# A change to a kernel

A Trainium2 kernel in Tile. Each change is traced through the code before it is run; then its result is given, and at the end why.

## The inputs

From the reference program:

~~~python
D_MODEL = 1024
BATCH = 1
SEQ = 128
DEPTH = 2
DEC_BATCH = 1
DEC_SEQ = 512
PAST_LEN = 128
GRID_W = 64
D_MIX = D_MODEL
LRU_W = D_MIX // 2
LRU_BLOCKS = 8
LRU_BW = LRU_W // LRU_BLOCKS
LRU_CONV = 4
LRU_C = 8.0
NA_HEADS = 4
NA_HD = 64
NA_W = NA_HEADS * NA_HD
NA_ROWS = 8
NA_COLS = 16
DF_HEADS = 4
DF_HD = 32
DF_VD = 2 * DF_HD
DF_QK_W = DF_HEADS * 2 * DF_HD
DF_V_W = DF_HEADS * DF_VD
D_IN = 2 * LRU_W + 3 * NA_W + 2 * DF_QK_W + DF_V_W
D_CAT = LRU_W + NA_W + DF_V_W
D_FF = 2816
FFN_CONV = 3
QBLOCK = 128
ROPE_BASE = 10000.0
EPS = 1e-6
NEG_INF = -1e30
N_MOD = 6
kernel_name = "hybrid_diffusion_prefix_trunk_step"
~~~

The reference program's inputs, by name, type and shape:

~~~text
x_prompt: float32 [1, 128, 1024]
x_sample: float32 [1, 512, 1024]
state_lru: float32 [1, 2, 2, 512]
cache_na_k: float32 [1, 2, 4, 128, 64]
cache_na_v: float32 [1, 2, 4, 128, 64]
cache_df_k: float32 [1, 2, 4, 2, 128, 32]
cache_df_v: float32 [1, 2, 4, 128, 64]
c: float32 [1, 1024]
c_ctx: float32 [1024]
ada_w: float32 [2, 1024, 6144]
ada_b: float32 [2, 6144]
norm_mix: float32 [2, 1024]
norm_ffn: float32 [2, 1024]
w_in: float32 [2, 1024, 2560]
lru_conv_w: float32 [2, 4, 512]
lru_conv_b: float32 [2, 512]
lru_wa: float32 [2, 2, 8, 64, 64]
lru_ba: float32 [2, 2, 512]
lru_wx: float32 [2, 2, 8, 64, 64]
lru_bx: float32 [2, 2, 512]
lru_lambda: float32 [2, 2, 512]
na_q_norm: float32 [2, 64]
na_k_norm: float32 [2, 64]
na_rpb: float32 [2, 4, 15, 31]
df_q_norm: float32 [2, 32]
df_k_norm: float32 [2, 32]
df_lambda: float32 [2, 4, 32]
df_subln: float32 [2, 64]
w_out: float32 [2, 1024, 1024]
ffn_up: float32 [2, 1024, 5632]
ffn_conv_w: float32 [2, 3, 5632]
ffn_conv_b: float32 [2, 5632]
ffn_down: float32 [2, 2816, 1024]
~~~

## The kernel

This version passes the check below. Parts that the changes do not touch are left out, as marked.

~~~python
import math
from contextlib import ExitStack, contextmanager
import numpy as np
import concourse.bass as bass
import concourse.tile as tile
from concourse import mybir
from concourse._compat import with_exitstack
F32 = mybir.dt.float32
FR = mybir.dt.float32r
I32 = mybir.dt.int32
AF = mybir.ActivationFunctionType
OP = mybir.AluOpType
AX = mybir.AxisListType
P = 128
D = 1024
KD = D // P
TP = 128
TS = 512
T = TP + TS
NT = T // P
HALF = ((0, 256), (256, 640))
SEG = ((0, 128, 1), (128, 640, 0))
HSEG = (((0, 128, 1), (128, 256, 0)), ((256, 640, 0),))
DEPTH = 2
D_IN = 2560
FF = 2816
EPS = 1e-6
NEG = -1e30
V_ADAB, V_NMIX, V_NFFN, V_CW, V_CB, V_BA, V_BX, V_LAM, V_ST = 0, 48, 56, 64, 80, 84, 92, 100, 108
V_SUB, V_GQ, V_GK, V_R1 = 116, 117, 118, 119
V_W0, V_W1, V_W2, V_FB, V_N = 119, 163, 207, 251, 295
C_ID, C_COS, C_SIN, C_MASK, C_N = 0, 128, 256, 384, 480
KOFF = (0, 8, 24, 32)
KTYPE = (0, 1, 1, 2)
def shape_constants():
# ... lines 36 to 50 left out
    for ty, (q0, k0) in enumerate(((0, 0), (16, 8), (48, 32))):
# ... lines 52 to 54 left out
    return c
def dram(ap, off, dims):
    return bass.AP(tensor=ap.tensor, offset=ap.offset + off, ap=[list(d) for d in dims])
@with_exitstack
def trunk_kernel(ctx: ExitStack, tc: tile.TileContext, A, O):
    nc = tc.nc
    PS = bass.MemoryType.PSUM
    const = ctx.enter_context(tc.tile_pool(name="const", bufs=1))
    tiny = ctx.enter_context(tc.tile_pool(name="tiny", bufs=4))
    gen = ctx.enter_context(tc.tile_pool(name="gen", bufs=8))
    rawp = ctx.enter_context(tc.tile_pool(name="rawp", bufs=2))
    ring = ctx.enter_context(tc.tile_pool(name="ring", bufs=4))
    hpool = ctx.enter_context(tc.tile_pool(name="hpool", bufs=1))
    xpool = ctx.enter_context(tc.tile_pool(name="xpool", bufs=1))
    scratch = ctx.enter_context(tc.tile_pool(name="scratch", bufs=1, space=bass.MemoryType.DRAM))
    ps_m = ctx.enter_context(tc.tile_pool(name="ps_m", bufs=3, space=PS))
    ps_s = ctx.enter_context(tc.tile_pool(name="ps_s", bufs=2, space=PS))
    ps_t = ctx.enter_context(tc.tile_pool(name="ps_t", bufs=2, space=PS))
    ps_a = ctx.enter_context(tc.tile_pool(name="ps_a", bufs=1, space=PS))
    def g_tile(w=T, dt=F32, name="g"):
        t = gen.tile([P, T], dt, tag="g", name=name)
        return t if w == T else t[:, :w]
    def pT_tile(w):
        return gen.tile([P, T], F32, tag="pT", name="pT", bufs=2)[:, :w]
    def raw_tile(name="raw"):
        return rawp.tile([P, 2048], F32, tag="raw", name=name)
    def m_tile():
        return ps_m.tile([P, 512], F32, tag="m", name="m")
    def o_tile():
        return ps_a.tile([P, 512], F32, tag="ada", name="o")
    def t_tile():
        return ps_t.tile([P, 512], F32, tag="t", name="t")
    def s_tile():
        return ps_s.tile([P, 512], F32, tag="s", name="s")
    def copy(eng, out, in_):
        if eng == "a":
            nc.scalar.activation(out, in_, AF.Copy)
        elif eng == "v":
            nc.vector.tensor_copy(out, in_)
        else:
            nc.gpsimd.tensor_copy(out, in_)
    def sub(out, a, b, eng=None):
        (eng or nc.vector).tensor_tensor(out, a, b, op=OP.subtract)
    def rsqrt(v, n, name="rs"):
        yi = tiny.tile([P, n], I32, tag=f"yi{n}", name=name, bufs=2)
        nc.vector.tensor_scalar(yi, v.bitcast(I32), -0.5, float(0x5F3759DF), op0=OP.mult, op1=OP.add)
        y = yi.bitcast(F32)
        w = tiny.tile([P, n], F32, tag=f"yw{n}", name=name + "w", bufs=2)
        for _ in range(3):
            nc.vector.scalar_tensor_tensor(w, y, -0.5, y, op0=OP.mult, op1=OP.mult)
            nc.vector.tensor_tensor(w, w, v, op=OP.mult)
            nc.vector.scalar_tensor_tensor(y, w, 1.5, y, op0=OP.add, op1=OP.mult)
        return y
    cst = const.tile([P, C_N], F32, name="cst")
    nc.sync.dma_start(cst, A["consts"])
    ident = cst[:, C_ID:C_ID + P]
    ones = const.tile([P, P], F32, name="ones")
    nc.vector.memset(ones, 1.0)
    vec = [const.tile([P, V_N], F32, name=f"vec{l}") for l in range(DEPTH)]
    cT = const.tile([P, KD, 32], F32, name="cT")
    mod = [const.tile([P, 48, 2], F32, name=f"mod{l}") for l in range(DEPTH)]
    scl = [const.tile([P, 2, KD, 2], F32, name=f"scl{l}") for l in range(DEPTH)]
    csp = const.tile([P, 2, 16], F32, name="csp")
    nlam = const.tile([P, DEPTH], F32, name="nlam")
    rope = [[None, None] for l in range(DEPTH)]
    gna = const.tile([P, DEPTH, 64], F32, name="gna")
    gdf = const.tile([P, DEPTH, 2, 32], F32, name="gdf")
    xt = xpool.tile([P, KD, T], F32, tag="xt", name="xt")
    xd = scratch.tile([DEPTH, P, KD, T], F32, name="xd")
    ssqt = const.tile([P, T], F32, name="ssq")
    ssq = [ssqt[:, lo:hi] for lo, hi in HALF]
    nstate = const.tile([P, DEPTH, 2, 4], F32, name="nstate")
    cin = g_tile(P, name="cin")
    nc.sync.dma_start(cin[0:8], dram(A["c"], 0, ((128, 8), (1, 128))))
    nc.sync.dma_start(cin[8:16], dram(A["c_ctx"], 0, ((128, 8), (1, 128))))
    h = [hpool.tile([P, KD, T], FR, tag=f"h{i}", name=f"pre{i}").bitcast(F32).rearrange("p k t -> p (k t)")
         for i in range(2)]
    xin = [h[0][:, t * D:t * D + D] for t in range(NT)]
    for t in range(NT):
        src = A["x_prompt"] if t == 0 else A["x_sample"]
        nc.sync.dma_start(xin[t], dram(src, max(t - 1, 0) * P * D, ((D, P), (1, D))))
    def rows_in(l, groups, at0):
        row = g_tile(P, name="vr")
        top = 0
        for at, src, off, n in groups:
            if n > 0:
                nc.sync.dma_start(row[at - at0:at - at0 + n], dram(A[src], off, ((128, n), (1, 128))))
            else:
                n = 1
                for h in range(2):
                    nc.sync.dma_start(row[at - at0:at - at0 + 1, h * 64:h * 64 + 64],
                                      dram(A[src], off, ((64, 1), (1, 64))))
            top = at - at0 + n
        return row, top, at0
    def rows_out(l, rows):
        row, n, at = rows
        pt = s_tile()
        nc.tensor.transpose(pt[:, :n], row[:n, :], ident[:n, :n])
        copy("v", vec[l][:, at:at + n], pt[:, :n])
    def vecs_a(l):
        return [rows_in(l, ((V_ADAB, "ada_b", l * 6144, 48), (V_NMIX, "norm_mix", l * D, 8),
                            (V_NFFN, "norm_ffn", l * D, 8)), 0)]
    def vecs_b(l):
        return [rows_in(l, ((V_CW, "lru_conv_w", l * 2048, 16), (V_CB, "lru_conv_b", l * 512, 4),
                            (V_BA, "lru_ba", l * 1024, 8), (V_BX, "lru_bx", l * 1024, 8),
                            (V_LAM, "lru_lambda", l * 1024, 8), (V_ST, "state_lru", l * 1024, 8),
                            (V_SUB, "df_subln", l * 64, 0), (V_GQ, "na_q_norm", l * 64, 0),
                            (V_GK, "na_k_norm", l * 64, 0)), V_CW),
                rows_in(l, ((V_W0, "ffn_conv_w", l * 6 * FF, 88),), V_W0),
                rows_in(l, ((V_W2, "ffn_conv_w", l * 6 * FF + 88 * 128, 44), (V_FB, "ffn_conv_b", l * 2 * FF, 44)), V_W2)]
    def ada_load(l, g, k, w):
        nc.sync.dma_start(w, dram(A["ada_w"], (l * D + k * P) * 6144 + g * 2048, ((6144, P), (1, 2048))))
        return w
    def ada_group(l, g, ws=None):
        acc = ps_a.tile([P, 512], F32, tag="ada", name="ada")
        for k in range(KD):
            w = ws[k] if ws else ada_load(l, g, k, raw_tile("adaw"))
            for q in range(4):
                nc.tensor.matmul(acc[32 * q:32 * q + 32], cT[:, k], w[:, q * 512:q * 512 + 512],
                                 start=(k == 0), stop=(k == KD - 1))
            yield
        row = g_tile(512, name="adar")
        copy("a", row, acc)
        pt = s_tile()
        for u in range(4):
            nc.tensor.transpose(pt[:, u * P:u * P + P], row[:, u * P:u * P + P], ident)
        o = mod[l][:, g * 16:g * 16 + 16, :]
        for s in range(2):
            nc.vector.tensor_tensor(
                o[:, :, s].rearrange("p (g u) -> p u g", u=4),
                pt.rearrange("p (u g c) -> p u g c", u=4, g=4)[:, :, :, s],
                vec[l][:, V_ADAB + g * 16:V_ADAB + g * 16 + 16].rearrange("p (g u) -> p u g", u=4), op=OP.add)
        if g in (0, 2):
            w = 0 if g == 0 else 1
            sc = mod[l][:, 8:16] if g == 0 else mod[l][:, 32:40]
            gv = vec[l][:, V_NMIX:V_NMIX + 8] if g == 0 else vec[l][:, V_NFFN:V_NFFN + 8]
            for s in range(2):
                nc.vector.scalar_tensor_tensor(scl[l][:, w, :, s], sc[:, :, s], 1.0, gv, op0=OP.add, op1=OP.mult)
    @contextmanager
    def later(n):
        tc.cur_priority += n
        yield
        tc.cur_priority -= n
    def finish(gens):
        for g in gens:
            for _ in g:
                pass
    rbs = [None, None]
    side = [None, None]
    def norm_stats(hf):
        lo, hi = HALF[hf]
        nb = (hi - lo) // P
        pt = t_tile()
        for b in range(nb):
            nc.tensor.matmul(pt[:, b:b + 1], ssq[hf][:, b * P:b * P + P], ones[:, 0:1], start=True, stop=True)
        v = tiny.tile([P, nb], F32, tag=f"nv{nb}", name="nv")
        nc.vector.tensor_scalar(v, pt[:, :nb], 1.0 / D, EPS, op0=OP.mult, op1=OP.add)
        r = rsqrt(v, nb, "nr")
        rbs[hf] = t_tile()
        for b in range(nb):
            dg = g_tile(P, name="dg")
            nc.vector.tensor_scalar(dg, ident, r[:, b:b + 1], None, op0=OP.mult)
            nc.tensor.matmul(rbs[hf][:, b * P:b * P + P], ones, dg, start=True, stop=True)
    def norm_apply(xt, l, which, hf, h, ks=range(KD)):
        lo, hi = HALF[hf]
        sh = 0 if which == 0 else 24
        for k in ks:
            x = g_tile(hi - lo, name="xn")
            rb = rbs[hf][:, :hi - lo]
            hk, lk = h[0][:, k, lo:hi], h[1][:, k, lo:hi]
            if hf == 0:
                nc.vector.tensor_tensor(x, xt[:, k, lo:hi], rb, op=OP.mult)
                for a, b, s in HSEG[hf]:
                    xs = x[:, a - lo:b - lo]
                    nc.scalar.activation(xs, xs, AF.Identity, bias=mod[l][:, sh + k, s:s + 1],
                                         scale=scl[l][:, which, k, s:s + 1])
                copy("va"[k % 2], hk, x)
                sub(lk, x, hk.bitcast(F32))
                continue
            bs = mod[l][:, sh + k, 0:1]
            nc.vector.scalar_tensor_tensor(x, xt[:, k, lo:hi], scl[l][:, which, k, 0:1], rb, op0=OP.mult, op1=OP.mult)
            if k % 4 == 2:
                nc.scalar.activation(x, x, AF.Identity, bias=bs)
                copy("a", hk, x)
                sub(lk, x, hk.bitcast(F32), nc.gpsimd)
            else:
                nc.scalar.activation(hk, x, AF.Identity, bias=bs)
                nc.vector.scalar_tensor_tensor(lk, x, bs, hk.bitcast(F32), op0=OP.add, op1=OP.subtract)
    def norm_half(xt, l, which, hf, h):
        norm_stats(hf)
        norm_apply(xt, l, which, hf, h)
    pt = t_tile()
    nc.tensor.transpose(pt[:, :16], cin[0:16, :], ident[:16, :16])
    nc.vector.memset(cT, 0.0)
    sg = tiny.tile([P, 16], F32, tag="sg", name="sg")
    nc.scalar.activation(sg, pt[:, :16], AF.Sigmoid)
    nc.vector.tensor_tensor(cT[:, :, 0:2].rearrange("p k s -> p s k"),
                            sg.rearrange("p (s k) -> p s k", s=2),
                            pt[:, :16].rearrange("p (s k) -> p s k", s=2), op=OP.mult)
    def lx_load(l):
        raws = []
        for jp in range(2):
            raw = raw_tile("lx").rearrange("p (j k c) -> p j k c", j=2, k=8)
            for jj in range(2):
                nc.sync.dma_start(raw[:, jj], dram(A["w_in"], l * D * D_IN + (jp * 2 + jj) * P,
                                                   ((D_IN, P), (P * D_IN, 8), (1, P))))
                raws.append(raw[:, jj])
        return raws
    early = vecs_a(0)
    with tc.tile_pool(name="pro", bufs=1) as pro:
        ws = [h[1][:, k * 2048:k * 2048 + 2048] for k in range(2)]
        ws += [pro.tile([P, 2048], F32, name=f"pro{k}") for k in range(2, KD)]
        for k in range(KD):
            ada_load(0, 0, k, ws[k])
        raws = lx_load(0)
        for r in early:
            rows_out(0, r)
        for t in range(NT):
            tok = slice(t * P, t * P + P)
            hf = 0 if t < 2 else 1
            sst = ssq[hf][:, t * P - HALF[hf][0]:(t + 1) * P - HALF[hf][0]]
            for q in range(2):
                pt = (m_tile, s_tile)[q]()
                for u in range(4):
                    nc.tensor.transpose(pt[:, u * P:u * P + P], xin[t][:, (q * 4 + u) * P:(q * 4 + u + 1) * P], ident)
                copy("av"[q], xt[:, q * 4:q * 4 + 4, tok], pt.rearrange("p (u c) -> p u c", u=4))
            for q in range(2):
                s = g_tile(512, name="sq")
                nc.scalar.activation(s.rearrange("p (u c) -> p u c", u=4), xt[:, q * 4:q * 4 + 4, tok], AF.Square)
                a = sst if q == 0 else g_tile(P, name="sa")
                nc.vector.reduce_sum(a, s.rearrange("p (u c) -> p c u", u=4), axis=AX.X)
            nc.vector.tensor_tensor(sst, sst, a, op=OP.add)
        for hf in range(2):
            norm_stats(hf)
        finish([ada_group(0, 0, ws)])
    vl = [vec[l][:, V_LAM:V_LAM + 8] for l in range(DEPTH)]
    def lru_consts(l):
        w = [tiny.tile([P, 8], F32, tag=f"sp{i}", name=f"sp{i}", bufs=1) for i in range(4)]
        ab, z, r, s = w
        nc.vector.scalar_tensor_tensor(ab, vl[l], -1.0, vl[l], op0=OP.mult, op1=OP.max)
        nc.scalar.activation(z, ab, AF.Exp, scale=-1.0)
        nc.vector.tensor_scalar(r, z, 2.0, None, op0=OP.add)
        nc.vector.reciprocal(r, r)
        nc.vector.tensor_tensor(z, z, r, op=OP.mult)
        nc.vector.tensor_tensor(r, z, z, op=OP.mult)
        nc.vector.tensor_scalar(s, r, 1.0 / 15, 1.0 / 13, op0=OP.mult, op1=OP.add)
        for k in (11, 9, 7, 5, 3, 1):
            nc.vector.tensor_tensor(s, s, r, op=OP.mult)
            nc.vector.tensor_scalar(s, s, 1.0 / k, None, op0=OP.add)
        nc.vector.tensor_tensor(s, s, z, op=OP.mult)
        nc.vector.tensor_scalar(ab, vl[l], -1.0, 0.0, op0=OP.mult, op1=OP.max)
        nc.vector.scalar_tensor_tensor(ab, s, 2.0, ab, op0=OP.mult, op1=OP.add)
        nc.vector.tensor_scalar(csp[:, 0, l * 8:l * 8 + 8], ab, 8.0, None, op0=OP.mult)
        nc.vector.tensor_scalar(csp[:, 1, l * 8:l * 8 + 8], ab, -8.0, None, op0=OP.mult)
    def attn_consts(l):
        lam_init = 0.8 - 0.6 * math.exp(-0.3 * l)
        lv = g_tile(128, name="lv")
        nc.sync.dma_start(lv, dram(A["df_lambda"], l * 128, ((0, P), (1, 128))))
        lv = lv.rearrange("p (a b d) -> p a b d", a=2, b=2)
        pr = g_tile(64, name="lp").rearrange("p (a d) -> p a d", a=2)
        nc.vector.tensor_tensor(pr, lv[:, :, 0], lv[:, :, 1], op=OP.mult)
        e = tiny.tile([P, 2], F32, tag="lam", name="lam", bufs=1)
        nc.vector.reduce_sum(e, pr, axis=AX.X)
        nc.scalar.activation(e, e, AF.Exp)
        sub(nlam[:, l:l + 1], e[:, 1:2], e[:, 0:1])
        nc.vector.tensor_scalar(nlam[:, l:l + 1], nlam[:, l:l + 1], -lam_init, None, op0=OP.add)
        nc.sync.dma_start(gna[:, l], dram(A["na_k_norm"], l * 64, ((0, P), (1, 64))))
        nc.sync.dma_start(gdf[:, l, 0], dram(A["df_q_norm"], l * 32, ((0, P), (1, 32))))
        nc.sync.dma_start(gdf[:, l, 1], dram(A["df_k_norm"], l * 32, ((0, P), (1, 32))))
        nc.vector.tensor_scalar(gdf[:, l, 0], gdf[:, l, 0], 32 ** -0.5, None, op0=OP.mult)
        nc.vector.tensor_scalar(vec[l][:, V_GQ:V_GQ + 1], vec[l][:, V_GQ:V_GQ + 1], 0.125, None, op0=OP.mult)
        cos = cst[:, C_COS:C_COS + P].rearrange("p (t f) -> p t f", t=4)
        sin = cst[:, C_SIN:C_SIN + P].rearrange("p (t a h f) -> p t a h f", t=4, a=2, h=2)
        for w in range(2):
            rope[l][w] = const.tile([P, 2, 4, 32], F32, tag=f"rope{w}", name=f"rope{l}{w}")
# ... lines 330 to 336 left out
    def unit(src, k, eng="a"):
        wh = ring.tile([P, 1024], FR, tag="wh", name="wh")
        wl = ring.tile([P, 1024], FR, tag="wl", name="wl")
        n = int(np.prod(src.shape[1:]))
        wh, wl = [w[:, :n].rearrange("p (k c) -> p k c", k=k) for w in (wh, wl)]
        copy(eng, wh, src)
        sub(wl, src, wh.bitcast(F32))
        return wh, wl
    def wsplit(raw, nk, ncol, by_k=False, eng="a"):
        raw = raw[:, :nk * ncol].rearrange("p (k c) -> p k c", k=nk)
        kk, cc = (nk // 2, ncol) if by_k else (nk, ncol // 2)
        parts = [unit(raw[:, i * kk:i * kk + kk] if by_k else raw[:, :, i * cc:i * cc + cc], kk, eng)
                 for i in range(2)]
        def get(k, c0, c1):
            i = k // kk if by_k else c0 // cc
            k, o = (k - i * kk, 0) if by_k else (k, i * cc)
            return tuple(w[:, k, c0 - o:c1 - o] for w in parts[i])
        return get
    def weights(src, off, row, nk, ncol, by_k=False, eng="a"):
        wl = raw_tile("w")
        nc.sync.dma_start(wl[:, :nk * ncol].rearrange("p (k c) -> p k c", k=nk),
                          dram(src, off, ((row, P), (P * row, nk), (1, ncol))))
        return wsplit(wl, nk, ncol, by_k, eng)
    def cols(x, k, lo, hi):
        if k is None:
            return x[:, 0, lo:hi], x[:, 1, lo:hi]
        return x[0][:, k, lo:hi], x[1][:, k, lo:hi]
    def mm3(out, pairs):
        n = len(pairs)
        for i, (st, mv) in enumerate(pairs):
            nc.tensor.matmul(out, st[0], mv[0], start=(i == 0), stop=False)
            nc.tensor.matmul(out, st[0], mv[1], start=False, stop=False)
            nc.tensor.matmul(out, st[1], mv[0], start=False, stop=(i == n - 1))
    def mm3_all(groups, ks):
        for k in ks:
            for out, st, mv in groups:
                a, b = st(k), mv(k)
                nc.tensor.matmul(out, a[0], b[0], start=(k == ks[0]), stop=False)
                nc.tensor.matmul(out, a[1], b[0], start=False, stop=False)
                nc.tensor.matmul(out, a[0], b[1], start=False, stop=(k == ks[-1]))
    def store_x(l, xt):
        for q in range(2):
            nc.sync.dma_start(xd[l, :, q * 4:q * 4 + 4, :], xt[:, q * 4:q * 4 + 4, :])
    def load_x(l):
        xt = xpool.tile([P, KD, T], F32, tag="xt", name="xt")
        for q in range(2):
            nc.sync.dma_start(xt[:, q * 4:q * 4 + 4, :], xd[l, :, q * 4:q * 4 + 4, :])
        return xt
    def write_out(xt, hf):
        for t in range(HALF[hf][0] // P, HALF[hf][1] // P):
            row = raw_tile("yo")[:, :D]
            for q in range(2):
                pt = m_tile()
                for u in range(4):
                    nc.tensor.transpose(pt[:, u * P:u * P + P], xt[:, q * 4 + u, t * P:t * P + P], ident)
                copy("av"[q], row[:, q * 512:q * 512 + 512], pt)
            dst = O["yp"] if t == 0 else O["ys"]
            nc.sync.dma_start(dram(dst, max(t - 1, 0) * P * D, ((D, P), (1, D))), row)
    def h_tiles():
        return [hpool.tile([P, KD, T], FR, tag=f"h{i}", name=f"h{i}") for i in range(2)]
    def accumulate(xt, l, gate, m, hf, ps, stats):
        lo, hi = HALF[hf]
        for a, b, s in HSEG[hf]:
            nc.vector.scalar_tensor_tensor(xt[:, m, a:b], ps[:, a - lo:b - lo], mod[l][:, gate + m, s:s + 1],
                                           xt[:, m, a:b], op0=OP.mult, op1=OP.add)
        if stats:
            if m == 1:
                side[hf] = g_tile(hi - lo, name="sp")
            q = ssq[hf] if m == 0 else side[hf] if m == 1 else g_tile(hi - lo, name="sq")
            nc.scalar.activation(q, xt[:, m, lo:hi], AF.Square)
            if m in (3, 5):
                nc.gpsimd.tensor_tensor(side[hf], side[hf], q, op=OP.add)
            elif m > 1:
                nc.vector.tensor_tensor(ssq[hf], ssq[hf], q, op=OP.add)
            if m == 6:
                nc.vector.tensor_tensor(ssq[hf], ssq[hf], side[hf], op=OP.add)
    def up_weights(l, i):
        raw = raw_tile("up")
        w3 = raw.rearrange("p (k c) -> p k c", k=8)
        for v in range(2):
            nc.sync.dma_start(w3[:, :, v * P:v * P + P], dram(A["ffn_up"], l * D * 2 * FF + v * FF + i * P,
                                                            ((2 * FF, P), (P * 2 * FF, 8), (1, P))))
        return wsplit(raw, 8, 256)
    def mixer(xt, l, h, mix, ada, pre):
# ... lines 421 to 424 left out
        def big(name, dt=F32):
            return mix.tile([P, 2, T], dt, tag="big", name=name, bufs=8)
        def zb(name, dt=F32):
            return mix.tile([P, 2, T], dt, tag="zb", name=name, bufs=3)
        def z_tile(name):
            return mix.tile([P, 256], F32, tag="z", name=name, bufs=2)
        def small(name):
            return tiny.tile([P, 1], F32, tag=name, name=name)
        def heads(x, nh):
            return x.rearrange("p (h d) -> p h d", h=nh)
        def flat(x):
            return x.rearrange("p a b -> p (a b)")
        glgs = [big(f"glg{i}") for i in range(2)]
        glg = [glgs[j // 2][:, j % 2] for j in range(4)]
        gw = ring.tile([P, 1024], F32, tag="wh", name="gw")
        gw = gw.rearrange("p (k n j) -> p k n j", k=2, n=8)
        for kd, src in enumerate((A["lru_wa"], A["lru_wx"])):
            for par in range(2):
                nc.sync.dma_start(gw[par * 64:par * 64 + 64, kd],
                                  dram(src, l * 65536 + par * 4096, ((64, 64), (8192, 8), (1, 64))))
        def feat_half(st, hf, use):
            lo, hi = HALF[hf]
            ps = m_tile()[:, :hi - lo]
            mm3(ps, [(st(k), cols(h, k, lo, hi)) for k in range(KD)])
            use(lo, hi, ps)
        def lx_halves(*jh):
            groups = []
            for j, hf in jh:
                lo, hi = HALF[hf]
                groups.append((m_tile()[:, :hi - lo], lambda k, j=j: tuple(w[:, k] for w in units[j]),
                               lambda k, lo=lo, hi=hi: cols(h, k, lo, hi)))
            mm3_all(groups, range(KD))
            for (j, hf), g in zip(jh, groups):
                copy("a", glg[j][:, HALF[hf][0]:HALF[hf][1]], g[0])
        tail = []
        def act(*args, **kw):
            i = nc.scalar.activation(*args, **kw)
            if tail:
                tc.add_manual_dep(i.ins, tail[-1].ins.name, mybir.DependencyInfo(
                    mybir.DependencyClass.NoSync, mybir.DependencyReason.DATA), reason="table order")
            tail.append(i)
        state = {}
        def lru_conv(j):
            lx = glg[j]
            xc = g_tile(name="xc")
            wc = lambda t: vec[l][:, V_CW + t * 4 + j:V_CW + t * 4 + j + 1]
            nc.scalar.activation(xc, lx, AF.Identity, bias=vec[l][:, V_CB + j:V_CB + j + 1], scale=wc(1))
            for t, sft in ((0, -1), (2, 1), (3, 2)):
                for a, b, _ in SEG:
                    oa, ob = max(a, a - sft), min(b, b - sft)
                    nc.vector.scalar_tensor_tensor(xc[:, oa:ob], lx[:, oa + sft:ob + sft], wc(t), xc[:, oa:ob],
                                                   op0=OP.mult, op1=OP.add)
            state[j] = xc
# ... lines 478 to 496 left out
        def lru_decay(j):
            r, i, th = state[j]
            for dr in range(2):
                ci = l * 8 + dr * 4 + j
                act(r[:, dr], r[:, dr], AF.Exp, scale=csp[:, 1, ci:ci + 1])
                q = g_tile(name="q")
                nc.vector.tensor_tensor(q, r[:, dr], r[:, dr], op=OP.mult)
                nc.vector.scalar_tensor_tensor(th[:, dr], q, 1.0, th[:, dr], op0=OP.add, op1=OP.mult)
# ... lines 505 to 523 left out
        def prep():
            if jobs:
                ready.append(jobs.pop(0)())
        def take():
            if not ready:
                prep()
            return ready.pop(0)
# ... lines 531 to 542 left out
        for jp in range(2):
# ... lines 544 to 552 left out
        naset = xpool.tile([P, KD * T], F32, tag="xt", name="naset")
        def part(at, *dims):
            n = int(np.prod(dims))
            names = "abcd"[:len(dims)]
            return naset[:, at:at + n].rearrange(f"p ({' '.join(names)}) -> p {' '.join(names)}",
                                                 **dict(zip(names[1:], dims[1:])))
# ... lines 559 to 567 left out
        dvc = mix.tile([P, 256], F32, name="dvc")
        dkp = mix.tile([P, 256], F32, name="dkp")
        nvd = scratch.tile([TS, 256], F32, name=f"nvd{l}")
        t2d = scratch.tile([60, 16, 48], F32, name=f"t2d{l}")
# ... lines 572 to 576 left out
        def cache(src, nh, hd):
            return dram(A[src], l * 32768, ((hd, P), (P * hd, nh), (1, hd)))
# ... lines 579 to 582 left out
        def tok_chunk(body):
            w = take()
            for t0, n in ((0, 2), (2, 2), (4, 1)):
                ps = m_tile()
                for t in range(t0, t0 + n):
                    c = (t - t0) * 256
                    mm3(ps[:, c:c + 256], [(cols(h, k, t * P, t * P + P), w(k, 0, 256)) for k in range(KD)])
                body(t0, n, ps[:, :n * 256])
                if t0 == 0:
                    prep()
                next(ada, None)
        def normed_chunk(nh, hd):
            z = flat(zb("z")).rearrange("p (t c) -> p t c", t=NT)
            v = tiny.tile([P, NT * nh], F32, tag=f"v{nh}", name="v", bufs=2)
            def body(t, n, ps):
                copy("a", flat(z[:, t:t + n]), ps)
                nc.scalar.activation(ps, ps, AF.Square)
                nc.vector.reduce_sum(v[:, t * nh:(t + n) * nh], heads(ps, n * nh), axis=AX.X)
# ... lines 601 to 606 left out
        def transpose2(z):
            pt = t_tile()
            for f in range(2):
                nc.tensor.transpose(pt[:, f * P:f * P + P], z[:, f * P:f * P + P], ident)
            return pt[:, :256]
        copy("v", kc, heads(transpose2(kcr), 2))
        def out_cache(name, x, nh, hd):
            nc.sync.dma_start(dram(O[name], l * 32768, ((hd, P), (P * hd, nh), (1, hd))), heads(x, nh))
        gq = vec[l][:, V_GQ:V_GQ + 1]
        gk = vec[l][:, V_GK:V_GK + 1]
        def na_q():
            z = normed_chunk(4, 64)
            for t in range(NT):
                pt = transpose2(z[:, t])
                if t == 0:
                    nc.scalar.activation(qp, heads(pt, 2), AF.Copy, scale=gq)
                    continue
                i = t - 1
                for f in range(2):
                    o = qb[:, f, :, 6 - 2 * i:8 - 2 * i, :][:, :, ::-1, ::-1].rearrange("p b r c -> p r b c")
                    nc.scalar.activation(o, pt[:, f * P:f * P + P].rearrange("p (r b c) -> p r b c", r=2, b=4),
                                         AF.Copy, scale=gq)
        def na_k():
            z = normed_chunk(4, 64)
            ko = z_tile("ko")
            nc.vector.tensor_tensor(heads(ko, 4), heads(z[:, 0], 4), gna[:, l][:, None, :].to_broadcast([P, 4, 64]),
                                    op=OP.mult)
            out_cache("nk", ko, 4, 64)
            for t in range(NT):
                nc.scalar.activation(kt[:, :, t * P:t * P + P], heads(transpose2(z[:, t]), 2), AF.Copy, scale=gk)
        def na_v(t0, n, ps):
            for t in range(t0, t0 + n):
                src = ps[:, (t - t0) * 256:(t - t0) * 256 + 256]
                if t == 0:
                    copy("a", vp, src)
                    out_cache("nv", vp, 4, 64)
                else:
                    v = z_tile("nv")
                    copy("a", v, src)
                    nc.sync.dma_start(nvd[(t - 1) * P:t * P, :], v)
# ... lines 647 to 666 left out
        def stack(src, lead):
            st = g_tile(512, FR, name="st").rearrange("p (h w d) -> p h w d", h=4, w=4)
            hi, lo = (st[:, :, 0::3], st[:, :, 1:3]) if lead else (st[:, :, 0::2], st[:, :, 1::2])
            src = heads(src, 4)[:, :, None].to_broadcast([P, 4, 2, 32])
            copy("a", hi, src)
            sub(lo, src, hi.bitcast(F32))
            pt = t_tile()
            for hc in range(4):
                nc.tensor.transpose(pt[:, hc * P:hc * P + P], st[:, hc].rearrange("p w d -> p (w d)").bitcast(F32),
                                    ident)
            return heads(pt, 4)
        def df_k():
# ... lines 679 to 690 left out
            return ks
        def df_v(t, n, ps):
            copy("a", flat(dv[:, t:t + n]), ps)
            if t == 0:
                out_cache("dv", dv[:, 0], 4, 64)
        def transposed(p, nch):
            pT = pT_tile(nch * P)
            for c0 in range(0, nch, 4):
                n = min(4, nch - c0)
                pt = t_tile()
                for c in range(n):
                    nc.tensor.transpose(pt[:, c * P:c * P + P], p[:, (c0 + c) * P:(c0 + c + 1) * P], ident)
                copy("a", pT[:, c0 * P:(c0 + n) * P], pt[:, :n * P])
            return pT
        def normalised(p, src, nm, sm, scale=1.0):
            nc.scalar.activation(p, src, AF.Exp, bias=nm, scale=scale, accum_out=sm)
            nc.vector.reciprocal(sm, sm)
            nc.vector.tensor_scalar(p, p, sm, None, op0=OP.mult)
# ... lines 709 to 774 left out
        r0s = [tiny.tile([P, NT, 2], F32, tag="r0", name="r0", bufs=2) for f in range(2)]
# ... lines 776 to 827 left out
        def df_norm(f):
            yt = yts[f]
            sq = g_tile(name="sq")
            nc.scalar.activation(sq, yt, AF.Square)
            v = tiny.tile([P, 10], F32, tag="yv", name="yv", bufs=2)
            nc.vector.reduce_sum(v, heads(sq, 10), axis=AX.X)
            nc.vector.tensor_scalar(v, v, 1.0 / 64, EPS, op0=OP.mult, op1=OP.add)
            rs = rsqrt(v, 10, "yr")
            nc.vector.tensor_scalar(rs, rs, 1.0 - lam_init, None, op0=OP.mult)
            nc.vector.tensor_tensor(heads(yt, 10), heads(yt, 10), rs[:, :, None].to_broadcast([P, 10, 64]), op=OP.mult)
        def df_cat(f):
            for b0, b1 in ((0, 4), (4, 5)):
                pt = t_tile()
                for b in range(b0, b1):
                    nc.tensor.transpose(pt[:, (b - b0) * P:(b - b0 + 1) * P], yts[f][:, b * P:b * P + P], ident)
                hi, lo = cols(catd, f, b0 * P, b1 * P)
                nc.scalar.activation(hi, pt[:, :(b1 - b0) * P], AF.Copy, scale=subln)
                nc.vector.scalar_tensor_tensor(lo, pt[:, :(b1 - b0) * P], subln, hi.bitcast(F32), op0=OP.mult,
                                               op1=OP.subtract)
        def df_run(f, es):
            for b in range(NT):
                nxt = df_scores(f, b + 1) if b + 1 < NT else df_scores(1, 0) if f == 0 else None
                df_values(f, b, es)
                es = nxt
                if f == 1 and b == 1:
                    df_norm(0)
            return es
        es = df_run(0, df_scores(0, 0))
        for jp in range(2):
# ... lines 857 to 867 left out
        for jp, src in ((2, yna), (0, glgs[0]), (1, glgs[1])):
# ... lines 869 to 878 left out
        xt = load_x(l)
        def out_parts(batch, w, src, ks, m0, stats, ps=m_tile):
            groups = []
            for mm, hf in batch:
                lo, hi = HALF[hf]
                groups.append((ps()[:, :hi - lo], lambda k, mm=mm: w(k, mm * P, mm * P + P),
                               lambda k, lo=lo, hi=hi: cols(src, k, lo, hi)))
            mm3_all(groups, ks)
            for (mm, hf), g in zip(batch, groups):
                accumulate(xt, l, 16, m0 + mm, hf, g[0], stats)
        ka = (4, 5, 0, 1, 2, 3)
        for cg in range(4):
            wa = take()
            if cg == 0:
                out_parts([(0, 0), (0, 1), (1, 1)], wa, cat, ka, 0, False)
                prep()
                out_parts([(1, 0)], wa, cat, ka, 0, False)
                continue
            for mm in range(2):
                if mm:
                    prep()
                for hf in range(2 if cg < 3 else 1):
                    out_parts([(mm, hf)], wa, cat, ka, cg * 2, False)
        w = take()
        for m in range(8):
            out_parts([(m, 0)], w, catd, range(2), 0, True)
        norm_stats(0)
        for mm in range(2):
            out_parts([(mm, 1)], wa, cat, ka, 6, False, s_tile)
        prep()
        h = h_tiles()
# ... lines 910 to 915 left out
    def ffn(xt, l, h, fp, ada, last, pre):
        def up_halves(*parts):
            groups = []
            for w, v, r, hf in parts:
                lo, hi = HALF[hf]
                groups.append((m_tile()[:, :hi - lo], lambda k, w=w, v=v: w(k, v * P, v * P + P),
                               lambda k, lo=lo, hi=hi: cols(h, k, lo, hi)))
            mm3_all(groups, range(KD))
            for (w, v, r, hf), g in zip(parts, groups):
                copy("a", r[:, HALF[hf][0]:HALF[hf][1]], g[0])
        def f_tile(name):
            return fp.tile([P, T], F32, tag="f", name=name, bufs=7)
        def up(i, ah, al, w, rs):
            us = []
            if rs and i == 0:
                up_halves(*[(w, v, rs[v], 1) for v in range(2)])
            for v in range(2):
                r = rs[v] if rs else f_tile("raw")
                if not rs:
                    up_halves((w, v, r, 0))
                if not rs or i:
                    up_halves((w, v, r, 1))
                m = v * 22 + i
                u = f_tile("u")
                nc.scalar.activation(u, r, AF.Identity, bias=vec[l][:, V_FB + m:V_FB + m + 1],
                                     scale=vec[l][:, V_W1 + m:V_W1 + m + 1])
                for vv, sft in ((V_W0, -1), (V_W2, 1)):
                    for a, b, _ in SEG:
                        oa, ob = max(a, a - sft), min(b, b - sft)
                        nc.vector.scalar_tensor_tensor(u[:, oa:ob], r[:, oa + sft:ob + sft], vec[l][:, vv + m:vv + m + 1],
                                                       u[:, oa:ob], op0=OP.mult, op1=OP.add)
                us.append(u)
            nc.scalar.activation(us[1], us[1], AF.Gelu_apprx_tanh)
            nc.vector.tensor_tensor(us[0], us[0], us[1], op=OP.mult)
            copy("a", ah, us[0])
            sub(al, us[0], ah.bitcast(F32))
        fd = l * FF * D
        for p0, n in ((0, 8), (8, 8), (16, 6)):
            act = []
            for i in range(n):
                a = [fp.tile([P, T], FR, tag=f"act{w}", name=f"act{w}", bufs=8) for w in range(2)]
                if p0 + i == 0:
                    early = [[f_tile("raw") for v in range(2)] for _ in pre]
                    first = [(w, v, rs[v], 0) for w, rs in zip(pre, early) for v in range(2)]
                    up_halves(*first[:3])
                    up_halves(first[3])
                if p0 + i < len(pre):
                    up(p0 + i, *a, pre[p0 + i], early[p0 + i])
                else:
                    up(p0 + i, *a, up_weights(l, p0 + i), None)
                act.append(a)
                next(ada, None)
            def down(k0, nk, cg, ncol):
                return weights(A["ffn_down"], fd + (p0 + k0) * P * D + cg * ncol, D, nk, ncol)
            def part(w, c0, k0, nk, m, hf, stats):
                lo, hi = HALF[hf]
                ps = m_tile()[:, :hi - lo]
                mm3(ps, [(w(k, c0, c0 + P), [x[:, lo:hi] for x in act[k0 + k]]) for k in range(nk)])
                accumulate(xt, l, 40, m, hf, ps, stats)
            if n == 8:
                for m in range(8):
                    w = down(0, 8, m // 2, 256) if m % 2 == 0 else w
                    for hf in range(2):
                        part(w, m % 2 * P, 0, 8, m, hf, False)
            else:
                w = down(0, 2, 0, 1024)
                for m in range(8):
                    for hf in range(2):
                        part(w, m * P, 0, 2, m, hf, False)
                w = [down(2, 4, cg, 512) for cg in range(2)]
                for hf in range(2):
                    for m in range(8):
                        part(w[m // 4], m % 4 * P, 2, 4, m, hf, not last)
                        if hf and not last:
                            norm_apply(xt, l + 1, 0, 0, hn, [m])
                    if last:
                        write_out(xt, hf)
                    elif hf == 0:
                        finish([ada])
                        norm_stats(0)
                        raws = lx_load(l + 1)
                        hn = h_tiles()
                    else:
                        nxt = [unit(raws[j], 8) for j in range(3)], raws[3]
                        norm_half(xt, l + 1, 0, 1, hn)
        return (None, None) if last else (hn, nxt)
    def chain(*gens):
        for g in gens:
            yield from g
    h = h_tiles()
    units = [unit(raws[j], 8) for j in range(3)]
    norm_apply(xt, 0, 0, 0, h)
    norm_apply(xt, 0, 0, 1, h)
    pre = units, raws[3]
    for r in vecs_b(0):
        rows_out(0, r)
    lru_consts(0)
    for l in range(DEPTH):
        last = l + 1 == DEPTH
        ada = chain(ada_group(l, 1), ada_group(l, 2))
        with tc.tile_pool(name="mix", bufs=1) as mix:
            xt, h, pre = mixer(xt, l, h, mix, ada, pre)
        if not last:
            for r in vecs_a(l + 1) + vecs_b(l + 1):
                rows_out(l + 1, r)
            lru_consts(l + 1)
        ada = iter(()) if last else ada_group(l + 1, 0)
        with tc.tile_pool(name="ffn", bufs=1) as fp:
            h, pre = ffn(xt, l, h, fp, ada, last, pre)
    for l in range(DEPTH):
        for dr in range(2):
            nc.sync.dma_start(dram(O["st"], l * 1024 + dr * 512, ((1, P), (128, 4))), nstate[:, l, dr])
_INS = ["x_prompt", "x_sample", "state_lru", "cache_na_k", "cache_na_v", "cache_df_k", "cache_df_v", "c", "c_ctx",
        "ada_w", "ada_b", "norm_mix", "norm_ffn", "w_in", "lru_conv_w", "lru_conv_b", "lru_wa", "lru_ba", "lru_wx",
        "lru_bx", "lru_lambda", "na_q_norm", "na_k_norm", "na_rpb", "df_q_norm", "df_k_norm", "df_lambda", "df_subln",
        "w_out", "ffn_up", "ffn_conv_w", "ffn_conv_b", "ffn_down"]
_OUTS = [("yp", (1, 128, 1024)), ("ys", (1, 512, 1024)), ("st", (1, 2, 2, 512)), ("nk", (1, 2, 4, 128, 64)),
         ("nv", (1, 2, 4, 128, 64)), ("dk", (1, 2, 4, 2, 128, 32)), ("dv", (1, 2, 4, 128, 64))]
def kernel(**inputs):
    import concourse.bacc as _bacc
    from concourse.bass_utils import run_bass_kernel_spmd as _run
    nc = _bacc.Bacc("TRN2", target_bir_lowering=False, num_devices=1)
    arrays, ins, outs = {}, {}, {}
    data = {n: inputs[n] for n in _INS}
    data["consts"] = shape_constants()
    for name, a in data.items():
        a = np.ascontiguousarray(a)
        arrays[f"in_{name}_dram"] = a
        ins[name] = nc.dram_tensor(f"in_{name}_dram", a.shape, mybir.dt.from_np(a.dtype), kind="ExternalInput").ap()
    for i, (name, shape) in enumerate(_OUTS):
        outs[name] = nc.dram_tensor(f"out_{i}_dram", shape, F32, kind="ExternalOutput").ap()
# ... lines 1047 to 1051 left out
~~~

## The check

Each version is built for the chip and then run in the instruction-level simulator with its race detector on. The run must end, and the outputs must be finite and agree with the reference within bounds. A version can fail by a data race, a semaphore race, a deadlock, NaN or inf, wrong values, a read of memory that it has not written, or a refusal by the build. The simulator fills memory that was never written with NaN and refuses most reads of bytes that still belong to an earlier tile. Tile gives a tile its slot at its first write; tiles of one tag take their slots in the order in which the code first writes them, while other ready work may be reordered; a deadlock over slots is found when the kernel is built.

## Change 1, to the kernel above

~~~diff
--- before.py
+++ after.py
@@ -165,10 +165,10 @@
     def ada_load(l, g, k, w):
         nc.sync.dma_start(w, dram(A["ada_w"], (l * D + k * P) * 6144 + g * 2048, ((6144, P), (1, 2048))))
         return w
-    def ada_group(l, g, ws=None):
+    def ada_group(l, g):
         acc = ps_a.tile([P, 512], F32, tag="ada", name="ada")
         for k in range(KD):
-            w = ws[k] if ws else ada_load(l, g, k, raw_tile("adaw"))
+            w = ada_load(l, g, k, raw_tile("adaw"))
             for q in range(4):
                 nc.tensor.matmul(acc[32 * q:32 * q + 32], cT[:, k], w[:, q * 512:q * 512 + 512],
                                  start=(k == 0), stop=(k == KD - 1))
@@ -185,11 +185,30 @@
                 pt.rearrange("p (u g c) -> p u g c", u=4, g=4)[:, :, :, s],
                 vec[l][:, V_ADAB + g * 16:V_ADAB + g * 16 + 16].rearrange("p (g u) -> p u g", u=4), op=OP.add)
         if g in (0, 2):
-            w = 0 if g == 0 else 1
-            sc = mod[l][:, 8:16] if g == 0 else mod[l][:, 32:40]
-            gv = vec[l][:, V_NMIX:V_NMIX + 8] if g == 0 else vec[l][:, V_NFFN:V_NFFN + 8]
-            for s in range(2):
-                nc.vector.scalar_tensor_tensor(scl[l][:, w, :, s], sc[:, :, s], 1.0, gv, op0=OP.add, op1=OP.mult)
+            ada_scale(l, g // 2, 0, KD)
+    def ada_scale(l, w, k0, k1):
+        sc = mod[l][:, 8 + 24 * w + k0:8 + 24 * w + k1]
+        at = V_NFFN if w else V_NMIX
+        for s in range(2):
+            nc.vector.scalar_tensor_tensor(scl[l][:, w, k0:k1, s], sc[:, :, s], 1.0, vec[l][:, at + k0:at + k1],
+                                           op0=OP.add, op1=OP.mult)
+    def ada_first(half, ws):
+        acc = o_tile() if half == 0 else t_tile()
+        for k in range(KD):
+            for v in range(2):
+                nc.tensor.matmul(acc[32 * v:32 * v + 32], cT[:, k], ws[k][:, half, v], start=(k == 0),
+                                 stop=(k == KD - 1))
+        row = g_tile(512, name="adar")[:64]
+        copy("a", row, acc[:64])
+        pt = s_tile()[:, :256]
+        for u in range(4):
+            nc.tensor.transpose(pt[:, u * 64:u * 64 + 64], row[:, u * P:u * P + P], ident[:64, :64])
+        for s in range(2):
+            for v in range(2):
+                at = v * 8 + half * 4
+                nc.vector.tensor_tensor(mod[0][:, at:at + 4, s], pt.rearrange("p (u v c) -> p u v c", u=4, v=2)[:, :, v, s],
+                                        vec[0][:, V_ADAB + at:V_ADAB + at + 4], op=OP.add)
+        ada_scale(0, 0, half * 4, half * 4 + 4)
     @contextmanager
     def later(n):
         tc.cur_priority += n
@@ -251,9 +270,9 @@
     nc.vector.tensor_tensor(cT[:, :, 0:2].rearrange("p k s -> p s k"),
                             sg.rearrange("p (s k) -> p s k", s=2),
                             pt[:, :16].rearrange("p (s k) -> p s k", s=2), op=OP.mult)
-    def lx_load(l):
+    def lx_load(l, pairs=range(2)):
         raws = []
-        for jp in range(2):
+        for jp in pairs:
             raw = raw_tile("lx").rearrange("p (j k c) -> p j k c", j=2, k=8)
             for jj in range(2):
                 nc.sync.dma_start(raw[:, jj], dram(A["w_in"], l * D * D_IN + (jp * 2 + jj) * P,
@@ -264,9 +283,14 @@
     with tc.tile_pool(name="pro", bufs=1) as pro:
         ws = [h[1][:, k * 2048:k * 2048 + 2048] for k in range(2)]
         ws += [pro.tile([P, 2048], F32, name=f"pro{k}") for k in range(2, KD)]
-        for k in range(KD):
-            ada_load(0, 0, k, ws[k])
-        raws = lx_load(0)
+        ws = [w.rearrange("p (h v c) -> p h v c", h=2, v=2) for w in ws]
+        for half in range(2):
+            for k in range(KD):
+                nc.sync.dma_start(ws[k][:, half], dram(A["ada_w"], k * P * 6144 + half * 512,
+                                                       ((6144, P), (1024, 2), (1, 512))))
+            if half == 0:
+                raws = lx_load(0, [0])
+        raws += lx_load(0, [1])
         for r in early:
             rows_out(0, r)
         for t in range(NT):
@@ -286,7 +310,8 @@
             nc.vector.tensor_tensor(sst, sst, a, op=OP.add)
         for hf in range(2):
             norm_stats(hf)
-        finish([ada_group(0, 0, ws)])
+        for half in range(2):
+            ada_first(half, ws)
     vl = [vec[l][:, V_LAM:V_LAM + 8] for l in range(DEPTH)]
     def lru_consts(l):
         w = [tiny.tile([P, 8], F32, tag=f"sp{i}", name=f"sp{i}", bufs=1) for i in range(4)]
@@ -382,16 +407,15 @@
         for q in range(2):
             nc.sync.dma_start(xt[:, q * 4:q * 4 + 4, :], xd[l, :, q * 4:q * 4 + 4, :])
         return xt
-    def write_out(xt, hf):
+    def write_out(xt, hf, q):
         for t in range(HALF[hf][0] // P, HALF[hf][1] // P):
-            row = raw_tile("yo")[:, :D]
-            for q in range(2):
-                pt = m_tile()
-                for u in range(4):
-                    nc.tensor.transpose(pt[:, u * P:u * P + P], xt[:, q * 4 + u, t * P:t * P + P], ident)
-                copy("av"[q], row[:, q * 512:q * 512 + 512], pt)
+            pt = t_tile()
+            for u in range(4):
+                nc.tensor.transpose(pt[:, u * P:u * P + P], xt[:, q * 4 + u, t * P:t * P + P], ident)
+            row = g_tile(512, name="yo")
+            copy("av"[t % 2], row, pt)
             dst = O["yp"] if t == 0 else O["ys"]
-            nc.sync.dma_start(dram(dst, max(t - 1, 0) * P * D, ((D, P), (1, D))), row)
+            nc.sync.dma_start(dram(dst, max(t - 1, 0) * P * D + q * 512, ((D, P), (1, 512))), row)
     def h_tiles():
         return [hpool.tile([P, KD, T], FR, tag=f"h{i}", name=f"h{i}") for i in range(2)]
     def accumulate(xt, l, gate, m, hf, ps, stats):
@@ -950,6 +974,7 @@
             copy("a", ah, us[0])
             sub(al, us[0], ah.bitcast(F32))
         fd = l * FF * D
+        banks = [m_tile, m_tile, s_tile, m_tile, s_tile]
         for p0, n in ((0, 8), (8, 8), (16, 6)):
             act = []
             for i in range(n):
@@ -967,30 +992,38 @@
                 next(ada, None)
             def down(k0, nk, cg, ncol):
                 return weights(A["ffn_down"], fd + (p0 + k0) * P * D + cg * ncol, D, nk, ncol)
-            def part(w, c0, k0, nk, m, hf, stats):
-                lo, hi = HALF[hf]
-                ps = m_tile()[:, :hi - lo]
-                mm3(ps, [(w(k, c0, c0 + P), [x[:, lo:hi] for x in act[k0 + k]]) for k in range(nk)])
-                accumulate(xt, l, 40, m, hf, ps, stats)
+            def parts(batch, w, k0, nk, stats):
+                groups = []
+                for m, c0, hf in batch:
+                    lo, hi = HALF[hf]
+                    banks.append(banks.pop(0))
+                    groups.append((banks[-1]()[:, :hi - lo], lambda k, c0=c0: w(k, c0, c0 + P),
+                                   lambda k, lo=lo, hi=hi: [x[:, lo:hi] for x in act[k0 + k]]))
+                mm3_all(groups, range(nk))
+                for (m, c0, hf), g in zip(batch, groups):
+                    accumulate(xt, l, 40, m, hf, g[0], stats)
             if n == 8:
-                for m in range(8):
-                    w = down(0, 8, m // 2, 256) if m % 2 == 0 else w
-                    for hf in range(2):
-                        part(w, m % 2 * P, 0, 8, m, hf, False)
+                for m in range(0, 8, 2):
+                    w = down(0, 8, m // 2, 256)
+                    batch = [(m, 0, 0), (m, 0, 1), (m + 1, P, 1), (m + 1, P, 0)]
+                    for b in ([batch[:3], batch[3:]] if m == 0 else [[x] for x in batch]):
+                        parts(b, w, 0, 8, False)
             else:
                 w = down(0, 2, 0, 1024)
                 for m in range(8):
                     for hf in range(2):
-                        part(w, m * P, 0, 2, m, hf, False)
+                        parts([(m, m * P, hf)], w, 0, 2, False)
                 w = [down(2, 4, cg, 512) for cg in range(2)]
-                for hf in range(2):
+                for hf in (1, 0) if last else (0, 1):
                     for m in range(8):
-                        part(w[m // 4], m % 4 * P, 2, 4, m, hf, not last)
+                        parts([(m, m % 4 * P, hf)], w[m // 4], 2, 4, not last)
+                        if last and m % 4 == 3:
+                            write_out(xt, hf, m // 4)
                         if hf and not last:
                             norm_apply(xt, l + 1, 0, 0, hn, [m])
                     if last:
-                        write_out(xt, hf)
-                    elif hf == 0:
+                        continue
+                    if hf == 0:
                         finish([ada])
                         norm_stats(0)
                         raws = lx_load(l + 1)
@@ -1015,6 +1048,8 @@
         ada = chain(ada_group(l, 1), ada_group(l, 2))
         with tc.tile_pool(name="mix", bufs=1) as mix:
             xt, h, pre = mixer(xt, l, h, mix, ada, pre)
+        for dr in range(2):
+            nc.sync.dma_start(dram(O["st"], l * 1024 + dr * 512, ((1, P), (128, 4))), nstate[:, l, dr])
         if not last:
             for r in vecs_a(l + 1) + vecs_b(l + 1):
                 rows_out(l + 1, r)
@@ -1022,9 +1057,6 @@
         ada = iter(()) if last else ada_group(l + 1, 0)
         with tc.tile_pool(name="ffn", bufs=1) as fp:
             h, pre = ffn(xt, l, h, fp, ada, last, pre)
-    for l in range(DEPTH):
-        for dr in range(2):
-            nc.sync.dma_start(dram(O["st"], l * 1024 + dr * 512, ((1, P), (128, 4))), nstate[:, l, dr])
 _INS = ["x_prompt", "x_sample", "state_lru", "cache_na_k", "cache_na_v", "cache_df_k", "cache_df_v", "c", "c_ctx",
         "ada_w", "ada_b", "norm_mix", "norm_ffn", "w_in", "lru_conv_w", "lru_conv_b", "lru_wa", "lru_ba", "lru_wx",
         "lru_bx", "lru_lambda", "na_q_norm", "na_k_norm", "na_rpb", "df_q_norm", "df_k_norm", "df_lambda", "df_subln",
~~~

### Trace

1. The hunks, in order.
 - `ada_group` loses `ws`; its scale block moves to `ada_scale(l, w, k0, k1)`, which touches `scl`, `mod`, `vec`.
 - New `ada_first(half, ws)`: `acc` from `o_tile()` (PSUM tag "ada", 1 buf) or `t_tile()` (PSUM tag "t", 2 bufs); `row` from tag "g" (8 bufs); `pt` from tag "s" (2 bufs).
 - `lx_load` takes `pairs`.
 - The prologue views `ws` as (h v c), loads it in two halves and splits `lx_load`.
 - `finish([ada_group(0, 0, ws)])` becomes `ada_first(0, ws)`, `ada_first(1, ws)`.
 - `write_out(xt, hf, q)` uses tags "t" and "g" instead of "m" and "raw".
 - `ffn`: `part` becomes `parts` with a rotation of "m" and "s" banks; the last layer takes halves in order (1, 0) and writes out every 4 columns.
 - The `st` stores move into the layer loop.

2. Indices of the half loads. Each `ws[k]` of 2048 columns becomes [P, 2, 2, 512]. The source offset `k * P * 6144 + half * 512` with dims (6144, P), (1024, 2), (1, 512) gives column half\*512 + v\*1024 + c. For half 0: 0–511 and 1024–1535; for half 1: 512–1023 and 1536–2047. Both sides have shape [128, 2, 512]. All 2048 columns are written before both `ada_first` calls have read them.

3. Does `ada_first` put values in the right modulation columns? The matmuls write `acc[32 * v:32 * v + 32]`, v = 0, 1, with `cT[:, k]` of 32 columns, so partitions 0–63. `copy("a", row, acc[:64])` reads just those. `transpose(pt[:, u * 64:u * 64 + 64], row[:, u * P:u * P + P], ident[:64, :64])` takes [64, 128] to [128, 64]. Column u\*64 + 32\*v + s of `pt` then holds feature v\*8 + half\*4 + u for stream s. The destination is `mod[0][:, at:at + 4, s]` with `at = v * 8 + half * 4`: half 1, v 1 gives 12–15, which is source column 1536 onward over 128. The indexing agrees. Each add has one PSUM operand, `pt`, and `vec` in SBUF, legal for the vector engine.

4. `ada_scale(0, 0, half * 4, half * 4 + 4)`: half 0 reads `mod` 8–11, written by v = 1 of the same half; half 1 reads 12–15 likewise. For g = 2, `8 + 24 * 1` gives 32–39, as the old code had. `at = V_NFFN if w else V_NMIX` matches too. No wrong column here.

5. Accumulation flags: two groups, v = 0 and v = 1, are open together in one bank, on partitions 0–31 and 32–63. The Trainium skill's PSUM page states that the first matmul's clear covers a bank by the quadrants it writes, so groups in different quadrants of one bank are independent. The 32-column outputs fill exactly one quadrant each, and this suspicion falls away.

6. Slots of tag "t" in the prologue. `ps_t` has `bufs=2`. The writes in code order are:
 - the `cin` transpose tile, finished once `sg` and `cT` are made;
 - `norm_stats(0)`: `pt = t_tile()`, read by `tensor_scalar(v, pt[:, :nb], ...)` and finished there;
 - `rbs[0] = t_tile()`, written by the `ones`/`dg` matmuls;
 - `norm_stats(1)`: its `pt`, taking the slot that `norm_stats(0)`'s `pt` gave up, and finished;
 - `rbs[1] = t_tile()`, taking that slot again.

 After `norm_stats(1)`, one slot is `rbs[0]` and the other `rbs[1]`. The transposes of `xin` use `(m_tile, s_tile)[q]()`, and `rows_out` uses `s_tile`, so they take nothing from "t".

7. Who ends `rbs[0]` and `rbs[1]`? They are read by `rb = rbs[hf][:, :hi - lo]` in `norm_apply`. The calls are `norm_apply(xt, 0, 0, 0, h)` and `norm_apply(xt, 0, 0, 1, h)`, near the end of the printed kernel body, after `h = h_tiles()` and the `unit(raws[j], 8)` lines. A tile's release depends on all its accessors, so `rbs[0]` is held until its last reader, k = 7: `nc.vector.tensor_tensor(x, xt[:, k, lo:hi], rb, op=OP.mult)`.

8. Now `ada_first(1, ws)` runs in code right after both `norm_stats` calls: `acc = o_tile() if half == 0 else t_tile()`. Half 0 takes the "ada" bank, which is free. Half 1's first matmul into `acc` needs a "t" slot while both are held. Question: can the scheduler run `norm_apply(…, 0, h)` ahead so that `rbs[0]` frees up?

9. The reader writes `x = g_tile(hi - lo, name="xn")`, tag "g". In code order, tag "g" has `row = g_tile(512, name="adar")[:64]` of half 1 before any `xn`. Tiles of one tag are first written in code order, so the first `xn` write comes after the first write of half 1's `adar`. That write is `copy("a", row, acc[:64])`, which needs the matmuls into half 1's `acc`. The chain:
 - half 1's `acc` waits for a "t" slot, thus for the last reader of `rbs[0]` or `rbs[1]`;
 - those readers write `xn` tiles, whose first writes come after `adar` of half 1;
 - `adar` of half 1 waits for half 1's `acc`.

 The chain closes on itself.

10. Does `rbs[1]` offer another exit? Its readers `scalar_tensor_tensor(x, xt[:, k, lo:hi], scl[l][:, which, k, 0:1], rb, ...)` also write `xn` tiles of tag "g", later still. For k = 4–7 they also read `scl` columns 4–7, which only `ada_first(1)` produces through `ada_scale(0, 0, 4, 8)`. So `rbs[1]` waits for half 1 by data as well. Having eight "g" buffers does not help, since order rather than count holds the `xn` writes back. The `h[1]` storage adds a further wait: `ws[0]` and `ws[1]` lie in the "h1" tile, bufs 1, which half 1's matmuls must read before the new `h1` can be written.

11. What did the old line do? `finish([ada_group(0, 0, ws)])` used the "ada" bank and `s_tile`, no "t" slot, so both `rbs` could stay live across it. The new `t_tile()` is the only "t" request between `rbs[1]` and `norm_apply`. No lines left out lie between these points except the tail of `attn_consts`, partly left out, which is a definition; the mixer's body follows only later.

12. Remaining places. `lx_load(0, [0])` then `[1]` gives the same four `raws` and two raw slots, one per pair. In `parts`, the first batch of three takes m, m, s banks; the rotating list m, m, s, m, s never asks for more than two "m" and one "s" in that batch, within 3 and 2. Groups finish before `accumulate` reads them, and `accumulate` has one PSUM input. `mm3_all` uses `ks[0]` and `ks[-1]` of a range, which are defined.

13. `write_out(xt, hf, m // 4)` at m = 3 and m = 7 transposes columns 0–3 and 4–7 after their last `accumulate`; the order (1, 0) for the last layer uses neither `hn` nor `stats`. The row `g_tile(512)` has the width of the DMA, `q * 512` into D = 1024. By then the `rbs` of the last norm have had their readers, so "t" slots turn over. The `st` stores read `nstate[:, l, dr]` after the mixer; its writer is in the left-out `lru_scan`, inside that mixer.

14. Weighing: the index work of the new half-wise modulation holds, and the later hunks show no fault. The one fault is the "t" request of `ada_first(1, ws)` with both slots held by `rbs[0]` and `rbs[1]`. It does not depend on timing: every schedule that keeps the first-write order of a tag meets it, and the builder's slot allocation sees it first. The forecast is a deadlock over slots, found when the kernel is built.

Verdict before the run: it deadlocks (chance of passing: 4 in 100).

### Result

The version deadlocked.

~~~text
DeadlockException: Deadlock detected!
Tile naset_1029 (needed by I-1030, InstMemset from kernel.py::591) is waiting for a slot of tag 'xt' of pool 'xpool' (bufs=1); all of that tag's slots are held by xt_105.
Tile t_345 (needed by I-346, InstMatmult from kernel.py::199) is waiting for a slot of tag 't' (without tag= or offset=, a tile's tag is its name) of pool 'ps_t' (bufs=2); all of that tag's slots are held by t_280, t_305.
Tile wh_761 (needed by I-763, InstTensorCopy from kernel.py::93) is waiting for a slot of tag 'wh' (without tag= or offset=, a tile's tag is its name) of pool 'ring' (bufs=4); all of that tag's slots are held by gw_532, wh_378, wh_382, wh_386.
Tile w_1111 (needed by I-1112, InstDMACopy from kernel.py::382) is waiting for a slot of tag 'raw' of pool 'rawp' (bufs=2); all of that tag's slots are held by lx_157, w_1049.
Tile rope10_9735 (needed by I-9736, InstTensorTensor from kernel.py::356) is waiting for a slot of tag 'rope0' of pool 'const' (bufs=1); all of that tag's slots are held by rope00_1021.
Tile rope11_9739 (needed by I-9740, InstTensorTensor from kernel.py::356) is waiting for a slot of tag 'rope1' of pool 'const' (bufs=1); all of that tag's slots are held by rope01_1025.
If the tiles on a line above must be live at the same time, raise bufs= for their tag or give some of them another tag.
  line 1079, in kernel: with tile.TileContext(nc) as tc:
~~~

## Trying a fix

Steps 8 and 9 found this fault: `t_345` is the `acc` of `ada_first(1, ws)`, and `t_280` and `t_305` are `rbs[0]` and `rbs[1]`, filling both slots of `ps_t`. Half 1 needs a bank whose release awaits no `xn`; tag "m" has three and keeps the halves separate.

~~~diff
--- before.py
+++ after.py
@@ -194,5 +194,5 @@
                                            op0=OP.add, op1=OP.mult)
     def ada_first(half, ws):
-        acc = o_tile() if half == 0 else t_tile()
+        acc = o_tile() if half == 0 else m_tile()
         for k in range(KD):
             for v in range(2):
~~~

Earlier "m" tiles hold `xin` transposes, each released after its copy into `xt`, so half 1 gets a slot without any `norm_apply`; its own slot ends at `copy("a", row, acc[:64])`. Both `rbs` then keep the "t" slots as before. No buffer is added, so PSUM stays at eight banks. The remaining lines of the message look downstream of this wait. The main risk is a fault in the `parts` or `write_out` hunks that the deadlock hid, which seems small. Chance of passing: 88 in 100.

The patched version passed the check.

The run confirms that half 1's bank was the fault and that the `parts` and `write_out` hunks pass with it; it does not test a hunk alone, and the patched version was not run on a chip. The patch cures the deadlock and gives up no part of the change. By the code, `o_tile()` for both halves would also avoid this deadlock, with half 1's matmuls waiting for half 0's copy, but that version was not run.

## Why change 1 failed

The deciding rule is the check's: a slot is given at the first write, and tiles of one tag are first written in code order. So a tile must not wait for a slot when the release of every holder in turn needs that tile, either by data or because a last reader writes a tile that comes after the consumer's tile in the first-write order of another tag. Before the change, `ada_group(0, 0, ws)` took its banks from tag "ada" and `s_tile`, and asked for no "t" slot.

On a chip. The build stops while the instructions are being ordered, so no program exists and nothing reaches a chip.

The trace in hindsight. The forecast was right. Steps 6 to 10 decided it, and they hold. The message confirms the request and two held slots; that the holders are `rbs[0]` and `rbs[1]` follows from the code, and the order of tag "g" from the stated rule, as the message lists no "g" tile.

One remark in step 11 is false as written: the left-out lines of `mixer` also lie between those points, not only the tail of `attn_consts`. They stand in a definition first called after both `norm_apply` calls, so the verdict is unaffected.

Step 13 places the writer of `nstate` in the left-out `lru_scan`, which no printed line shows; the patched version keeps the moved `st` stores and passed. It also keeps the half-wise loads, columns, flags, `parts` and `write_out` of steps 2 to 5, 12 and 13, so the check found no second fault in them.

To carry over. When a step is moved to another tag, count the tiles of that tag still live at that point, such as `rbs`, against its `bufs`. If they fill it, check whether their last readers come after the new tile's consumer in another tag's first-write order or need its result.
